# A change to a kernel

A Trainium2 kernel in raw Bass. Each change is traced through the code before it is run; then its result is given, and at the end why.

## The inputs

From the reference program:

~~~python
D_MODEL = 2048
BATCH = 1
SEQ = 256
DEPTH = 1
DEC_BATCH = 8
DEC_SEQ = 1
PAST_LEN = 2048
PAGE_SIZE = 128
S5_WIDTH = D_MODEL // 2
S5_GROUP = 16
S5_GROUPS = S5_WIDTH // S5_GROUP
S5_STATE = 64
HG_WIDTH = D_MODEL // 2
HG_HEAD_DIM = 128
HG_HEADS = HG_WIDTH // HG_HEAD_DIM
HG_CHUNK = 64
SPLIT_SIZES = (S5_WIDTH, HG_WIDTH, HG_WIDTH, HG_WIDTH, HG_WIDTH, D_MODEL, D_MODEL)
IN_COLS = sum(SPLIT_SIZES)
SPLIT_POINTS = tuple(np.cumsum(SPLIT_SIZES)[:-1].tolist())
N_GROUPS = 4
EXPERTS_PER_GROUP = 8
N_EXPERTS = N_GROUPS * EXPERTS_PER_GROUP
TOP_K = 2
D_EXPERT = 256
PLE_DIM = 256
DEEPNORM_ALPHA = (2 * DEPTH) ** 0.25
DEEPNORM_BETA = (8 * DEPTH) ** -0.25
LN_EPS = 1e-5
RMS_EPS = 1e-6
DT_MIN = 1e-3
DT_MAX = 1e-1
kernel_name = "s5_hgrn2_gated_parallel_hiermoe_decoder_step"
F32 = jnp.float32
~~~

The reference program's inputs, by name, type and shape:

~~~text
x_prompt: float32 [1, 256, 2048]
x_sample: float32 [8, 1, 2048]
p_prompt: float32 [1, 1, 256, 256]
p_sample: float32 [1, 8, 1, 256]
state_s5_re: float32 [1, 8, 64, 64]
state_s5_im: float32 [1, 8, 64, 64]
state_hgrn: float32 [1, 8, 8, 128, 128]
w_in: float32 [1, 2048, 9216]
s5_lambda_re: float32 [1, 64, 64]
s5_lambda_im: float32 [1, 64, 64]
s5_log_dt: float32 [1, 64]
s5_b_re: float32 [1, 64, 64, 16]
s5_b_im: float32 [1, 64, 64, 16]
s5_c_re: float32 [1, 64, 16, 64]
s5_c_im: float32 [1, 64, 16, 64]
s5_d: float32 [1, 1024]
s5_w_glu: float32 [1, 1024, 1024]
hg_lower_bounds: float32 [1, 1024]
hg_norm_gain: float32 [1, 128]
w_branch_a: float32 [1, 1024, 2048]
w_branch_b: float32 [1, 1024, 2048]
w_out: float32 [1, 2048, 2048]
ln1_gain: float32 [1, 2048]
ln1_bias: float32 [1, 2048]
w_group_router: float32 [1, 2048, 4]
b_group_router: float32 [1, 4]
w_expert_router: float32 [1, 2048, 32]
b_expert_router: float32 [1, 32]
w_exp_gate: float32 [1, 32, 2048, 256]
w_exp_up: float32 [1, 32, 2048, 256]
w_exp_down: float32 [1, 32, 256, 2048]
w_ple_proj: float32 [1, 256, 2048]
w_ple_gate: float32 [1, 2048, 2048]
ln2_gain: float32 [1, 2048]
ln2_bias: float32 [1, 2048]
~~~

## The kernel

This version passes the check below. Parts that the changes do not touch are left out, as marked.

~~~python
from contextlib import ExitStack
import numpy as np
import concourse.bass as bass
from concourse import mybir
F32 = mybir.dt.float32
F32R = mybir.dt.float32r
I32 = mybir.dt.int32
U32 = mybir.dt.uint32
ALU = mybir.AluOpType
ACT = mybir.ActivationFunctionType
AX_X = mybir.AxisListType.X
P = 128
D = 2048
# ... lines 14 to 24 left out
NEXP = GROUPS * EPG
# ... lines 26 to 28 left out
FIXED = 8
WIDE = 12
PAIRS = [[2 * g, 2 * g + 1] for g in range(NEXP // 2)]
QUADS = [[WIDE + 4 * g + i for i in range(4)] for g in range((NEXP - WIDE) // 4)]
PLANS = [[[0, 1, 2, 3], [4, 5, 6, 7]] + QUADS[:2] + PAIRS[4:6] + QUADS[2:]] + [PAIRS] * 4
BLOCKS = [[[0, 1], [2, 3], [4, 5], [6, 7], [8]]] + [[[2 * b, 2 * b + 1] for b in range(len(PAIRS) // 2)]] * 4
# ... lines 35 to 40 left out
TOK = [(0, 128), (128, 128), (256, 8)]
# ... lines 42 to 73 left out
def build(nc, t, outs):
# ... lines 75 to 78 left out
    R_Z = R_XT + KD * NT * 4
# ... lines 80 to 83 left out
    R_AR = R_HI + RH * 8192
    assert R_AR + 59776 <= end
    used_const = [R_CONST]
    def at(name, off, shape, dt=F32):
        return nc.alloc_sbuf_tensor_at(name, shape, dt, offset=off)
# ... lines 89 to 96 left out
    ident = const("ident", [P, 128])
# ... lines 98 to 104 left out
    masks_at = used_const[0]
# ... lines 106 to 126 left out
    U = at("U", R_Z, [P, KW, NT])
    Q = at("Q", R_Z + ZSZ, [P, KW, NT])
    FG = at("FG", R_Z + 2 * ZSZ, [P, KW, NT])
    IV = at("IV", R_Z + 3 * ZSZ, [P, KW, NT])
    G = at("G", R_Z + 4 * ZSZ, [P, KW, NT])
# ... lines 132 to 141 left out
    BBT = at("BBT", R_AR + 32768, [P, 2, KW, 128])
    CT = at("CT", R_AR + 40960, [P, 2, KW, 128])
# ... lines 144 to 201 left out
    atok = at("atok", R_Z, [P, 3, D])
# ... lines 203 to 209 left out
    outh = at("outh", R_AR + 16384, [P, 2, 512], F32R)
    outl = at("outl", R_AR + 20480, [P, 2, 512], F32R)
    Xg = at("Xg", R_Z + 24576, [P, KD, 256])
    mslot = [at(f"mslot{n}", off, [P, 2048]) for n, off in enumerate(
        [R_GAB + 8192 * q for q in range(4)] + [R_RAW + 8192 * q for q in range(4)] + [R_HI, R_HI + 8192] +
        [R_Z + 8192 * (q + 1) for q in range(EXTRA)])]
    gsil = at("gsil", masks_at, [P, FE])
    hid = at("hid", masks_at + 1024, [P, FE])
    hidT = at("hidT", masks_at + 2048, [P, 2, 128])
    combg = at("combg", masks_at + 3072, [P, 2])
    ln2 = at("ln2", R_Z + 24576, [P, 2, D])
    ln2row = at("ln2row", finT_at, [16, 256])
    rowhi = at("rowhi", xs_at, [16, 256], F32R)
    rowlo = at("rowlo", xs_at + 1024, [16, 256], F32R)
    pick = at("pick", fin_at, [16, 16], F32R)
    ynorm = at("ynorm", R_GAB, [P, 3, D])
# ... lines 226 to 282 left out
    with ExitStack() as ctx:
        def sem(name):
            return ctx.enter_context(nc.semaphore(name))
        bank = [ctx.enter_context(nc.psum_tensor(f"bank{n}", [P, 512], F32)) for n in range(8)]
# ... lines 287 to 296 left out
        acc_read = [sem(f"bank{m}_read") for m in range(4)]
        sig_ready = sem("sigmoid_ready")
        misc_ready = sem("side_bank_ready")
        misc_read = {b: sem(f"side_bank{b}_read") for b in range(8)}
# ... lines 301 to 321 left out
        h_fin, h_done = sem("hg_final"), sem("hg_done")
        hpre, stat_done = sem("h_pre_ready"), sem("stats_taken")
        ln_var, ln_sq, ln_nmr = sem("variance"), sem("deviation"), sem("ln_scalars")
        gained = sem("gained")
# ... lines 326 to 331 stand in the diff
        r_exp, r_exp2 = sem("group_exp"), sem("expert_exp")
        gm_neg, e_diff = sem("group_max"), sem("expert_diff")
        comb_ready = sem("weights_ready")
        oh_ready, sel_ready, flag_ready = sem("groups_chosen"), sem("selection_ready"), sem("flag_ready")
# ... lines 336 to 342 left out
        out_high, out_low = sem("expert_out_high"), sem("expert_out_low")
# ... lines 344 to 363 left out
        for tau in range(NST):
            s5_at.setdefault(int(s5_time(tau) + 1e-6), []).append(tau)
        S5_END = int(s5_time(NST - 1)) + 1
        fin_at = {}
        for i in range(NST // 2):
            fin_at.setdefault(min(int(s5_time(2 * i + 1) + 1.5), S5_END), []).append(i)
        s5_pe = {}
        for i in range(NST // 2):
            events = [(s5_time(2 * i) - 0.5, "in", i)]
            if i < NST // 2 - 1:
                events.append((s5_time(2 * i + 2) + 0.25, "out", i))
            for when, what, pair in events:
                s5_pe.setdefault(int(4 * when + 1e-6), []).append((when, what, pair))
        hg_at = {}
        steps = [(at_, p) for p, at_ in enumerate([0, 1, 1.75, 2.5, 3.25, 4, 4.75, 5.25, 5.75, 6.25])]
        for hh in range(HG):
            steps += [(6.5 + 0.75 * hh, ("outer", hh)), (7.0 + 0.75 * hh, ("sample", hh)),
                      (7.5 + 0.75 * hh, ("turn", hh))]
        steps += [(10.0, "mean"), (10.5, "norm")]
        hg_quarter = {}
        for hg in range(2):
            for at_, p in sorted(steps, key=lambda x: x[0]):
                when = S5_END + 1 + (at_ + 11 * hg) * (N_GLU - S5_END - 1) / 22
                hg_at.setdefault(int(when), []).append((hg, p))
                hg_quarter[hg, p] = int(4 * when) % 4
        misc = {}
        uses = {b: 0 for b in range(8)}
        first_group = [sum(len(p) for p in PLANS[:rnd]) for rnd in range(len(PLANS))]
        first_block = [sum(len(b) for b in BLOCKS[:rnd]) for rnd in range(len(BLOCKS))]
        def block_of(rnd, g):
            for blk, groups in enumerate(BLOCKS[rnd]):
                if g in groups:
                    return blk, groups.index(g), g == groups[-1]
# ... lines 397 to 400 left out
        def ple_places(cb, kqs):
            for kq in kqs:
                m_at["pg", cb, kq] = len(m_size)
                m_size.append(16)
            if 3 in kqs:
                m_at["pp", cb] = len(m_size)
                m_size.append(16)
        def pieces(rnd, g):
            return ((0, 2), (2, 3), (3, 4)) if (rnd, g) == (0, len(PLANS[0]) - 1) else ((0, 2), (2, 4))
        def down_places(rnd, g):
            for h in range(len(pieces(rnd, g))):
                for i in range(len(PLANS[rnd][g])):
                    m_at["d", rnd, g, h, i] = len(m_size)
                    m_size.append(16)
        for rnd, plan in enumerate(PLANS):
            for g, experts in enumerate(plan):
                for s in range(4):
                    for i in range(len(experts)):
                        m_at["g", rnd, g, s, i] = len(m_size)
                        m_size.append(32)
# ... lines 421 to 427 left out
        def m_landed(eng, c):
            eng.wait_ge(m_land[lane(c)], sum(m_size[x] for x in range(c + 1) if lane(x) == lane(c)))
        def gate_up_done(eng, rnd, g):
            eng.wait_ge(m_used, m_at["g", rnd, g, 3, len(PLANS[rnd][g]) - 1] + 1)
# ... lines 432 to 437 stand in the diff
            return x.rearrange("p (k f) -> p k f", k=KD)
        def by_feature(x):
            return x.rearrange("p (k f) -> p f k", k=KD)
        def side_read(eng, name):
            n, b, use = misc[name]
            eng.wait_ge(misc_read[b], use)
        def summed(eng, blk, m):
            if m < 3:
                eng.wait_ge(acc_ready, 3 * blk + m + 1)
                return
            for b0, n0, kqs in ((BLK_O, N_O, 4), (BLK_BA, N_BA, 2), (BLK_BB, N_BB, 2),
                                (BLK_GLU, N_GLU, 2), (BLK_IN, N_IN, 4)):
                if blk >= b0:
                    eng.wait_ge(chunk_used, n0 + kqs * (blk - b0 + 1))
# ... lines 452 to 454 left out
        def _(pe):
            ring = [0, 1, 2, 3, 4, 5, 6, 7]
            def side(name):
                b = ring[0]
                ring.append(ring.pop(0))
                uses[b] += 1
                misc[name] = (len(misc), b, uses[b])
                if uses[b] > 1:
                    pe.wait_ge(misc_read[b], uses[b] - 1)
                return bank[b]
            def stored(name):
                side_read(pe, name)
            def mm(out, w, x, start, stop):
                return nc.tensor.matmul(out, w, x, start=start, stop=stop)
# ... lines 469 to 473 left out
            for k in range(KD):
# ... lines 475 to 477 left out
                for tt, (t0, tn) in enumerate(TOK):
                    last = nc.tensor.transpose(b[:, t0:t0 + tn], xtok[0:tn, tt, k * 128:(k + 1) * 128],
                                               ident[0:tn, 0:tn])
                last.then_inc(misc_ready, 1)
            ring[:] = [4, 5, 6, 7]
            for b in range(4):
                pe.wait_ge(misc_read[b], uses[b])
            def dense_chunk(n, blk, nk, kq, last_kq, xh, xl, xraw, slot, hslot, ahead=None):
                for m in range(4):
# ... lines 487 to 490 left out
                    for k in range(nk):
                        cols = slice(k * 512 + m * 128, k * 512 + (m + 1) * 128)
                        first, stop = kq == 0 and k == 0, last_kq and k == nk - 1
                        kx = kq * nk + k
                        if xh is None:
                            ins = mm(bank[m][:, 0:NT], raw[:, slot, cols], xraw[:, kx], first, stop)
                        else:
                            ins = mm3(bank[m][:, 0:NT], hi[:, hslot, cols], lo[:, slot, cols],
# ... lines 499 to 502 left out
            def s5_in(i):
                if i >= 1:
                    pe.wait_ge(bu_read, 2 * i)
                for ri in range(2):
                    for tau in (2 * i, 2 * i + 1):
                        k, j = divmod(tau, 4)
                        rows = slice(32 * j, 32 * j + 32)
                        last = mm(bank[4 + tau % 2][:, ri * T:(ri + 1) * T], BBT[rows, ri, k, :],
# ... lines 511 to 535 left out
            def hgrn(hg, p):
                H0 = hg * HG
                what, hh = p if isinstance(p, tuple) else (p, None)
                if p == 0:
                    if hg:
                        ring[:] = [6, 7]
                        for b in (4, 5):
                            pe.wait_ge(misc_read[b], uses[b])
# ... lines 544 to 556 left out
                if p in range(8):
# ... lines 558 to 561 left out
                    for hp in range(2):
# ... lines 563 to 565 left out
                        for q in range(4):
                            hh, c = 2 * hp + q // 2, q % 2
                            cs = slice(c * 128, (c + 1) * 128)
# ... lines 569 to 601 left out
                if what == "sample":
# ... lines 603 to 609 left out
                    for s in range(NB):
                        rows = slice(32 * (s % 4), 32 * (s % 4) + 32)
# ... lines 612 to 635 left out
            for c in range(N_GLU):
# ... lines 637 to 676 left out
                if c == 11:
                    ring[:] = [6, 7]
                    for b in (4, 5):
                        pe.wait_ge(misc_read[b], uses[b])
# ... lines 681 to 728 left out
            pe.wait_ge(misc_read[7], uses[7])
# ... lines 730 to 772 left out
            def fixed_counts():
                b = side("fixed")
                pe.wait_ge(oh_ready, 2)
                for tt, (t0, tn) in enumerate(TOK):
                    cs = slice(tt * FIXED, (tt + 1) * FIXED)
# ... lines 778 to 783 left out
            def counts():
                b = side("rank")
                pe.wait_ge(oh_ready, 3)
                for tt, (t0, tn) in enumerate(TOK):
                    cs = slice(tt * NEXP, (tt + 1) * NEXP)
# ... lines 789 to 794 left out
            downs = [0]
            ples = [0]
            def banks_free(m):
                if downs[0]:
                    pe.wait_ge(out_low, 4 * downs[0] - 3 + m)
# ... lines 800 to 817 left out
            def ple_projection(cb):
                c = m_at["pp", cb]
                m_landed(pe, c)
                for m in range(4):
                    pe.wait_ge(ple_sig, 4 * cb + m + 1)
                    for k in range(2):
                        last = mm(bank[m][:, 0:NT], mslot[lane(c)][:, k * 512 + m * 128:k * 512 + (m + 1) * 128],
# ... lines 825 to 829 left out
            def ple_tokens(cb):
                pe.wait_ge(ple_mul, 4 * cb + 4)
                for tt, (t0, tn) in enumerate(TOK):
                    b = side(("ple", cb, tt))
                    for q in range(4):
                        last = nc.tensor.transpose(b[0:tn, q * 128:(q + 1) * 128], plebuf[:, q, t0:t0 + tn],
                                                   ident[:, :])
                    last.then_inc(misc_ready, 1)
            stored("p0")
            stored("p1")
# ... lines 840 to 843 left out
            def rest(j):
                for tt, (t0, tn) in enumerate(TOK):
                    b = side(("rest", j, tt))
                    for q in range(4):
                        last = nc.tensor.transpose(b[0:tn, q * 128:(q + 1) * 128], HT[:, 4 * j + q, t0:t0 + tn],
                                                   ident[:, :])
                    last.then_inc(misc_ready, 1)
            def slots(rnd, g):
                ne = len(PLANS[rnd][g])
                blk, half, _ = block_of(rnd, g)
                cols, buf = slice(half * 128, (half + 1) * 128), blk % 2
                sel = [selm[:, buf, 0, cols].bitcast(F32), selm[:, buf, 1, cols].bitcast(F32),
                       sels[0:NB, buf, cols].bitcast(F32)]
                b = side(("st", rnd, g))
                for tt, (t0, tn) in enumerate(TOK):
                    last = nc.tensor.transpose(b[:, t0:t0 + tn], sel[tt], ident[0:tn, 0:tn])
# ... lines 860 to 862 left out
                for tt, (t0, tn) in enumerate(TOK):
                    e0 = PLANS[rnd][g][0]
# ... lines 865 to 881 left out
            def spread_scalars():
                pe.wait_ge(diag_ready, 1)
                for i in range(2):
                    b = side(("spread", i))
                    for tt, (t0, tn) in enumerate(TOK):
                        last = mm(b[:, t0:t0 + tn], ones[0:tn, :], diag[0:tn, i, t0:t0 + tn], True, True)
                    last.then_inc(misc_ready, 1)
            def scatter(rnd, g, nb):
                if nb == 0:
                    stored(("st", rnd, g))
                pe.wait_ge(out_low, 4 * (first_group[rnd] + g) + nb + 1)
                for tt, (t0, tn) in enumerate(TOK):
# ... lines 894 to 908 stand in the diff
                    mm(banks[tt][0:tn, :], SelT[:, g % 2, t0:t0 + tn], outl[:, nb % 2, :], False,
                       True).then_inc(misc_ready, 1)
            def gate_up(rnd, g, between):
                ne = len(PLANS[rnd][g])
                width = 128 // ne
                blk, place_in_block, _ = block_of(rnd, g)
                if place_in_block == 0 and (rnd, g) != (0, 0):
                    for u in range(5, 8):
                        stored(("ga", rnd, blk, u))
                if first_group[rnd] + g:
                    pe.wait_ge(hid_done, first_group[rnd] + g)
                else:
                    pe.wait_ge(misc_read[4], uses[4])
                for s in range(4):
                    slot = [m_at["g", rnd, g, s, i] for i in range(ne)]
                    if (rnd, g) == (0, 0):
                        for u in FIRST_GATHER[s]:
                            gather(0, 0, u)
                        stored(("ga", 0, 0, 2 * s))
                        stored(("ga", 0, 0, 2 * s + 1))
                    for i in range(ne):
                        m_landed(pe, slot[i])
                    for k in range(4):
                        kx = 4 * s + k
                        for i in range(ne):
                            rows = slice(width * i, width * (i + 1))
                            x = place_in_block * 128 + width * i
                            w = mslot[lane(slot[i])].rearrange("p (i k f) -> p k i f", k=4, i=2)
                            last = mm(bank[4][rows, :].rearrange("p (i f) -> p i f", i=2),
                                      Xg[:, kx, x:x + width], w[:, k], kx == 0, kx == 15)
# ... lines 939 to 952 stand in the diff
                    for nb in range(n0, n1):
                        banks_free(nb)
                        for j in range(2):
                            for i in range(ne):
                                rows = slice(width * i, width * (i + 1))
                                at_ = (j * (n1 - n0) + nb - n0) * 512
                                last = mm(bank[nb][rows, :], hidT[:, j, rows],
# ... lines 960 to 969 stand in the diff
                for j in range(2):
                    last = nc.tensor.transpose(b[:, j * 128:(j + 1) * 128], hid[:, j * 128:(j + 1) * 128],
                                               ident[:, :])
                last.then_inc(misc_ready, 1)
            def expert_round(rnd):
                groups = len(PLANS[rnd])
                if rnd == 0:
                    ring[:] = [5, 6, 7]
# ... lines 978 to 980 left out
                for g in range(groups):
                    nxt = next_block(rnd, g)
                    def between(s):
                        if g >= 2 and s < 2:
                            scatter(rnd, g - 2, 2 * s)
                            scatter(rnd, g - 2, 2 * s + 1)
# ... lines 987 to 997 left out
                        if (rnd, g, s) == (0, groups - 1, 3):
                            norm_rows(0)
                        if rnd == 0 and g in PLE_AT:
                            for kq in PLE_SLICE.get(s, ()):
                                ple_gate(PLE_AT[g], kq)
# ... lines 1003 to 1008 stand in the diff
                        ple_tokens(PLE_AT[g])
# ... lines 1010 to 1019 stand in the diff
                    b = side(("row", again, r))
                    for q in range(2):
                        one = pick[:, 2 * r + q:2 * r + q + 1].to_broadcast([16, 128])
                        mm(b[:, q * 256:(q + 1) * 256], one, rowhi[:, :], True, False)
                        last = mm(b[:, q * 256:(q + 1) * 256], one, rowlo[:, :], False, True)
# ... lines 1025 to 1028 left out
                pe.wait_ge(f_spread, again + 1)
                mm(b[:, 0:2], ssel[:, :], sscal[:, :], True, True).then_inc(misc_ready, 1)
            expert_round(0)
            spread_sample_scalars(0)
# ... lines 1033 to 1038 stand in the diff
                spread_sample_scalars(1)
        @block.sync
        def _(sp):
            cc = t["consts"]
# ... lines 1043 to 1058 left out
            sp.dma_start(ident[:, :], cc[:, C_ID:C_ID + 128]).then_inc(s_id, 16)
            for i, cs in enumerate((slice(0, D // 4), slice(D // 4, D // 2), slice(D // 2, D))):
                sp.dma_start(xtok[:, 0:2, cs], t["x_prompt"][0][:, cs].rearrange("(t p) d -> p t d", p=P)).then_inc(
                    s_x[i], 32)
                sp.dma_start(xtok[0:NB, 2, cs], t["x_sample"].rearrange("b a d -> (b a) d")[:, cs]).then_inc(
# ... lines 1064 to 1101 left out
            def expert_round(rnd):
                plan = PLANS[rnd]
# ... lines 1104 to 1107 left out
                def gate_up_load(g, s):
                    for i in range(len(plan[g])):
                        c = m_at["g", rnd, g, s, i]
                        slot_free(c)
                        for half, name in enumerate(("w_exp_gate", "w_exp_up")):
                            src = t[name][0, expert(g, i)].rearrange("o (p k) f -> p (o k) f", p=P)
                            dst = mslot[lane(c)][:, 1024 * half:1024 * (half + 1)]
                            sp.dma_start(dst.rearrange("p (k f) -> p k f", k=4),
                                         src[:, 4 * s:4 * s + 4, :]).then_inc(m_land[lane(c)], 16)
                def down_load(g):
                    for h, (n0, n1) in enumerate(pieces(rnd, g)):
                        for i in range(len(plan[g])):
# ... lines 1120 to 1122 left out
                            dst = mslot[lane(c)][:, 0:1024 * (n1 - n0)]
# ... lines 1124 to 1138 left out
            def store_rows(again):
                sp.wait_ge(f_turned, again + 1)
                sp.dma_start(srows[:, :], atok[0:NB, 2, :]).then_inc(f_small, 16)
                for tt, (t0, tn) in enumerate(TOK[0:2]):
                    dst = outs[0][0, t0:t0 + tn, :]
                    for half in range(2):
                        cs = slice(1024 * half, 1024 * (half + 1))
                        sp.wait_ge(f_out, 5 * again + 2 * tt + half + 1)
                        sp.dma_start(dst[:, cs], ynorm[0:tn, tt, cs]).then_inc(y_out, 16)
# ... lines 1148 to 1160 left out
        def _(pool):
# ... lines 1162 to 1195 left out
            for h in range(HEADS):
# ... lines 1197 to 1199 left out
                if h + 2 < HEADS:
                    pool.wait_ge(misc_ready, misc[("os", hg, hh)][0] + 1)
# ... lines 1202 to 1231 left out
            for tt in range(3):
                nc.gpsimd.memset(atok[:, tt, :], 0.0).then_inc(zeroed, 1)
# ... lines 1234 to 1236 left out
            pool.wait_ge(misc_ready, misc["ple", 3, 2][0] + 1)
# ... lines 1238 to 1243 left out
        def _(act):
            def side(name):
                n, b, use = misc[name]
                act.wait_ge(misc_ready, n + 1)
                return bank[b], misc_read[b]
            for k in range(KD):
                b, read = side(("x", k))
                nc.scalar.activation(XH[:, k, :], b[:, 0:NT], ACT.Copy).then_inc(xh_done, 1)
            act.wait_ge(landed[0], 16)
            for half in range(2):
                cs = slice(1024 * half, 1024 * (half + 1))
                nc.scalar.activation(hi[:, 0, cs], raw[:, 0, cs], ACT.Copy).then_inc((hi_first, hi_done)[half], 1)
            act.wait_ge(s_par, 48)
            nc.scalar.activation(dtn[:, :], dtn[:, :], ACT.Exp).then_inc(dt_exp, 1)
            def high(n):
# ... lines 1259 to 1263 left out
                nc.scalar.activation(hi[:, s % RH, :], raw[:, n % RD, :], ACT.Copy).then_inc(hi_done, 1)
            def hgrn(hg, p):
                what, hh = p if isinstance(p, tuple) else (p, None)
                if p == 0:
                    for c in range(2):
                        b, read = side(("v", hg, c))
                        nc.scalar.activation(vtok[:, c].rearrange("p h v -> p (h v)"), b[:, :],
                                             ACT.Copy).then_inc(read, 1)
                    act.wait_ge(h_zero, 2)
                    for name, dst, quads in (("sv", svq, (0, 64)), ("sk", skq, (0, 32))):
                        b, read = side((name, hg))
                        for r0 in quads:
                            nc.scalar.activation(dst[r0:r0 + NB, :], b[0:NB, :], ACT.Copy).then_inc(h_kvh, 1)
                if p == 8:
                    for c in range(2):
                        b, read = side(("k", hg, c))
                        nc.scalar.activation(ktok[:, c].rearrange("p h v -> p (h v)"), b[:, :],
                                             ACT.Copy).then_inc(read, 1)
                if p == 9:
                    b, read = side(("S", hg, 0))
                    nc.scalar.activation(S0[:, :, :].rearrange("p h v -> p (h v)"), b[:, :],
                                         ACT.Copy).then_inc(read, 1)
                if what == "sample":
# ... lines 1287 to 1290 left out
                    nc.scalar.activation(osam[:, hh % 2, :], b[:, 0:256], ACT.Copy).then_inc(read, 1)
# ... lines 1292 to 1299 left out
            def bulk(xh, xraw, ready):
                act.wait_ge(*ready)
                nc.scalar.activation(xh, xraw, ACT.Copy).then_inc(a_hi, 1)
            for c in range(N_GLU):
# ... lines 1304 to 1316 left out
                if c == 5 or c == 6:
                    for ri in range(2):
                        for half in range(2):
                            b, read = side((c, ri, half))
                            dst = (BBT, CT)[c - 5][:, ri, half * 4:half * 4 + 4, :].rearrange("p k n -> p (k n)")
                            nc.scalar.activation(dst, b[:, :], ACT.Copy,
                                                 scale=-1.0 if c == 6 and ri else 1.0).then_inc(read, 1)
                if c == 7:
                    b, read = side("s")
                    nc.scalar.activation(sT[:, :, :].rearrange("p r n -> p (r n)"), b[:, :], ACT.Copy).then_inc(
                        read, 1)
                for i in fin_at.get(c, []):
                    act.wait_ge(xt_ready, 2 * i + 2)
                    nc.scalar.activation(fin[:, :, 2 * i:2 * i + 2],
                                         xpair[i % 2][:, :, :, T - 1].rearrange("p t r -> p r t"),
                                         ACT.Copy).then_inc(fin_read, 1)
# ... lines 1333 to 1343 left out
                if c % 4 == 3:
                    for m in range(4):
# ... lines 1346 to 1353 left out
                        dst = (U, Q, FG, IV, G)[z][:, j] if z < 5 else (
                            GA[:, J - 5 * KW] if J < 5 * KW + KD else GB[:, J - 5 * KW - KD])
                        func = {0: ACT.Copy, 1: ACT.Silu, 3: ACT.Copy, 4: ACT.Silu}
                        nc.scalar.activation(dst, src, func[z] if z in func else ACT.Sigmoid).then_inc(
                            acc_read[m], 1)
            bulk(YBH[:, :, :], G[:, :, :], (h_done, 1))
            for n in range(N_GLU, N_END):
# ... lines 1361 to 1368 left out
                if n < N_BB and n % 2 == 1:
                    blk, b0 = (n - N_GLU) // 2, BLK_GLU
                    for m in range(4):
# ... lines 1372 to 1374 left out
                        nc.scalar.activation(sigtmp[:, k % 2, :], bank[m][:, 0:NT], ACT.Sigmoid).then_inc(
                            sig_ready, 1)
                if n == N_O:
                    for k in range(2):
                        b, read = side(f"p{k}")
                        nc.scalar.activation(pT[:, k, :], b[:, 0:NT], ACT.Copy).then_inc(read, 1)
                def to_htok(j):
                    for tt, (t0, tn) in enumerate(TOK):
                        b, read = side(("h", j, tt))
                        act.wait_ge(stat_done, 3 * j + tt + 1)
                        nc.scalar.activation(by_feature(htok[0:tn, tt, :])[:, 32 * j:32 * j + 32, :],
                                             b[0:tn, :].rearrange("p (f k) -> p f k", k=KD),
                                             ACT.Copy).then_inc(read, 1)
# ... lines 1388 to 1392 left out
                if n == N_END - 1:
                    to_htok(3)
                    act.wait_ge(logT_done, 1)
                    nc.scalar.activation(logT[:, :], bank[7][0:36, 0:NT], ACT.Copy).then_inc(logT_read, 1)
# ... lines 1397 to 1399 left out
                    for n, tt in enumerate(NORM_ORDER):
                        tn = TOK[tt][1]
# ... lines 1402 to 1404 left out
                        if n == 0:
                            act.wait_ge(norm_act, 1)
                            act.wait_ge(zeroed, 1)
                            nc.scalar.activation(hS[0:NB], by_k(htok[0:NB, 2, :]), ACT.Copy).then_inc(h_high, 1)
            for half in range(2):
                ks = slice(8 * half, 8 * half + 8)
                for tt in range(2):
                    act.wait_ge(norm_act, 2 + tt)
                    nc.scalar.activation(hH[:, tt, ks], by_k(htok[:, tt, :])[:, ks], ACT.Copy).then_inc(h_high, 1)
# ... lines 1414 to 1424 left out
            def ple_sigmoid(cb):
                if cb:
                    act.wait_ge(misc_ready, misc["ple", cb - 1, 2][0] + 1)
                for m in range(4):
# ... lines 1429 to 1432 left out
                    nc.scalar.activation(plebuf[:, m, :], bank[m][:, 0:NT], ACT.Sigmoid).then_inc(ple_sig, 1)
            def slots(rnd, g):
                b, read = side(("st", rnd, g))
                nc.scalar.activation(SelT[:, g % 2, :], b[:, 0:NT], ACT.Copy).then_inc(read, 1)
                b, read = side(("cg", rnd, g))
                ne = len(PLANS[rnd][g])
                width = 128 // ne
                for i in range(ne):
                    rows = slice(width * i, width * (i + 1))
                    last = nc.scalar.activation(combg[rows, g % 2:g % 2 + 1], b[rows, i:i + 1], ACT.Copy)
                last.then_inc(read, 1)
            def gather(rnd, blk, u):
                b, read = side(("ga", rnd, blk, u))
                n = 128 * len(BLOCKS[rnd][blk])
                for k in range(2 * u, 2 * u + 2):
                    cs = slice(k % 2 * 256, k % 2 * 256 + n)
                    last = nc.scalar.activation(Xg[:, k, 0:n], b[:, cs], ACT.Identity, bias=ln1[:, 1, k:k + 1],
                                                scale=ln1[:, 0, k:k + 1])
# ... lines 1451 to 1457 stand in the diff
                        act.wait_ge(misc_ready, misc[("sc", *group_before(rnd, g), nb + 2, 2)][0] + 1)
                    else:
                        act.wait_ge(sel_ready, 2)
                    nc.scalar.activation(outh[:, nb % 2, :], bank[nb][:, :], ACT.Copy).then_inc(out_high, 1)
            def copy_sums(g, nb):
                for tt, (t0, tn) in enumerate(TOK):
# ... lines 1464 to 1478 stand in the diff
            def turn(rnd, g):
                b, read = side(("hid", rnd, g))
                nc.scalar.activation(hidT[:, :, :].rearrange("p j s -> p (j s)"), b[:, 0:256], ACT.Copy).then_inc(
                    read, 1)
            def expert_round(rnd):
                groups = len(PLANS[rnd])
                if rnd == 1:
                    act.wait_ge(f_out, 5)
                for u in range(8):
                    gather(rnd, 0, u)
                for g in range(groups):
                    nxt = next_block(rnd, g)
                    early = 6 if nxt is not None else 0
                    if (rnd, g) == (0, groups - 1):
                        act.wait_ge(ln2_ld, 32)
                        act.wait_ge(misc_ready, misc["ple", 3, 2][0] + 1)
                        nc.scalar.activation(pick[:, :], ident[0:16, 0:16], ACT.Copy)
                        nc.scalar.activation(rowhi[:, :], ln2row[:, :], ACT.Copy).then_inc(row_high, 1)
                    if g >= 2:
                        store(rnd, g - 2)
# ... lines 1499 to 1504 left out
                    if (rnd, g) == (0, groups - 1):
                        norm_rows(0)
                    for u in range(early, 8 if nxt is not None else early):
                        gather(rnd, nxt, u)
                    if rnd == 0 and g in PLE_AT:
# ... lines 1510 to 1519 stand in the diff
                    if r == 0:
                        gate_up_done(act, *((4, len(PLANS[4]) - 1) if again else (0, len(PLANS[0]) - 1)))
                    nc.scalar.activation(ln2[:, r // 4, (r % 4) * 512:(r % 4 + 1) * 512], b[:, :],
                                         ACT.Copy).then_inc(read, 1)
# ... lines 1524 to 1531 left out
            with act.If(more > 0):
                for rnd in range(1, len(PLANS)):
# ... lines 1534 to 1537 left out
        def _(dve):
# ... lines 1539 to 1546 left out
            def side(name):
                n, b, use = misc[name]
                dve.wait_ge(misc_ready, n + 1)
                return bank[b], misc_read[b]
# ... lines 1551 to 1560 left out
            for half in range(2):
                cs = slice(1024 * half, 1024 * (half + 1))
                dve.wait_ge((hi_first, hi_done)[half], 1)
                v.tensor_tensor(lo[:, 0, cs], raw[:, 0, cs], hi[:, 0, cs].bitcast(F32),
# ... lines 1565 to 1635 left out
            def output_matrix():
# ... lines 1637 to 1639 left out
                for ri in range(2):
                    dst = yblk[:, ri].rearrange("p t c -> p (t c)").rearrange("p (k g n) -> p k g n", g=2, n=64)
# ... lines 1642 to 1644 left out
            def last_powers(i, steps):
# ... lines 1646 to 1650 left out
                dst, x, y, op = ((Pr, cr, ci, ALU.subtract), (Pi, ci, cr, ALU.add))[i]
# ... lines 1652 to 1789 left out
            def scores(hg, i):
                for hp in range(2):
# ... lines 1792 to 1797 left out
                    v.copy_predicated(
                        Sc[:, 2 * hp:2 * hp + 2].rearrange("p h c t -> p (h c) t"),
                        masks[:, i, :].bitcast(U32).unsqueeze(1).to_broadcast([P, 4, 128]),
                        bank[4 + n % 2][:, :].rearrange("p (q t) -> p q t", q=4)).then_inc(h_scread, 1)
            def spread(hg, hh):
                if hh == 0:
                    side_read(dve, ("sv", hg))
                else:
                    dve.wait_ge(misc_ready, misc["ou", hg, hh - 1, 1][0] + 1)
# ... lines 1807 to 2115 left out
            def select(rnd, blk):
                plan = PLANS[rnd]
                groups = BLOCKS[rnd][blk]
                if blk >= 2:
                    dve.wait_ge(misc_ready, misc["cg", rnd, BLOCKS[rnd][blk - 2][-1]][0] + 1)
# ... lines 2121 to 2142 left out
            for n in range(N_GLU, N_END):
# ... lines 2144 to 2167 left out
                if N_BB <= n < N_BA and n % 2 == 1:
                    for m in range(4):
                        J = 4 * ((n - N_BB) // 2) + m
                        summed(dve, BLK_BB + J // 4, m)
                        v.tensor_tensor(GB[:, J, :], bank[m][:, 0:NT], GB[:, J, :], ALU.mult).then_inc(
                            acc_read[m], 1)
                if N_BA <= n < N_O and n % 2 == 1:
                    blk = (n - N_BA) // 2
                    for m in range(4):
                        J = 4 * blk + m
                        summed(dve, BLK_BA + blk, m)
                        v.tensor_tensor(GA[:, J, :], bank[m][:, 0:NT], GA[:, J, :], ALU.mult).then_inc(
# ... lines 2180 to 2186 left out
                if N_O <= n and (n - N_O) % 4 == 3:
                    for m in range(4):
                        J = n - N_O - 3 + m
                        summed(dve, BLK_O + J // 4, m)
                        v.scalar_tensor_tensor(out=XT[:, J, :], in0=XT[:, J, :], scalar=ALPHA,
                                               in1=bank[m][:, 0:NT], op0=ALU.mult, op1=ALU.add).then_inc(
# ... lines 2193 to 2271 left out
            def ple_product(cb):
                for m in range(4):
# ... lines 2274 to 2277 left out
                    v.tensor_tensor(plebuf[:, m, :], bank[m][:, 0:NT], plebuf[:, m, :], ALU.mult).then_inc(
                        ple_mul, 1)
            def ple_add(cb):
                for tt, (t0, tn) in enumerate(TOK):
                    b, read = side(("ple", cb, tt))
                    cs = slice(cb * 512, (cb + 1) * 512)
                    v.tensor_tensor(atok[0:tn, tt, cs], atok[0:tn, tt, cs], b[0:tn, :], ALU.add).then_inc(read, 1)
# ... lines 2285 to 2290 left out
            def rest(j):
                for tt, (t0, tn) in enumerate(TOK):
                    b, read = side(("rest", j, tt))
                    x = atok[0:tn, tt, j * 512:(j + 1) * 512]
# ... lines 2295 to 2299 left out
            def scatter(rnd, g, nb):
                for tt, (t0, tn) in enumerate(TOK):
                    b, read = side(("sc", rnd, g, nb, tt))
                    cs = slice(nb * 512, (nb + 1) * 512)
                    v.tensor_tensor(atok[0:tn, tt, cs], atok[0:tn, tt, cs], b[0:tn, :], ALU.add).then_inc(read, 1)
                if nb == 3:
                    for tt in range(3):
                        side_read(dve, ("sc", rnd, g, nb, tt))
            def store(rnd, g, nb):
                dve.wait_ge(out_high, 4 * (first_group[rnd] + g) + nb + 1)
                v.tensor_tensor(outl[:, nb % 2, :], bank[nb][:, :], outh[:, nb % 2, :].bitcast(F32),
                                ALU.subtract).then_inc(out_low, 1)
            def give_back(rnd, g, more=False):
                store(rnd, g, 0)
                store(rnd, g, 1)
                scatter(rnd, g, 0)
                store(rnd, g, 2)
                scatter(rnd, g, 1)
                if more:
                    rest(0)
                store(rnd, g, 3)
                scatter(rnd, g, 2)
                scatter(rnd, g, 3)
                if more:
                    for j in range(1, 4):
                        rest(j)
            def hidden(rnd, g):
                dve.wait_ge(silu_done, first_group[rnd] + g + 1)
                side_read(dve, ("cg", rnd, g))
                v.scalar_tensor_tensor(out=hid[:, :], in0=bank[4][:, FE:2 * FE], scalar=combg[:, g % 2:g % 2 + 1],
                                       in1=gsil[:, :], op0=ALU.mult, op1=ALU.mult).then_inc(hid_done, 1)
            def expert_round(rnd):
                groups = len(PLANS[rnd])
                if rnd:
                    for tt, (t0, tn) in enumerate(TOK):
                        for cs, taken in ((slice(0, FIXED), 64 if rnd > 1 else 32), (slice(FIXED, WIDE), 64),
                                          (slice(WIDE, NEXP), 64 if rnd > 1 else 32)):
                            link(v.tensor_scalar(rank[0:tn, tt, cs], rank[0:tn, tt, cs], -float(taken), None,
                                                 ALU.add))
                    settle()
                    dve.wait_ge(misc_ready, misc["cg", rnd - 1, len(PLANS[rnd - 1]) - 1][0] + 1)
                    select(rnd, 0)
                    select(rnd, 1)
                for g in range(groups):
                    if (rnd, g) == (0, 1):
                        dve.wait_ge(zeroed, 6)
                    if (rnd, g) == (0, groups - 1):
# ... lines 2347 to 2349 left out
                    if g >= 2:
                        give_back(rnd, g - 2, (rnd, g) == (0, REST_AT))
                    hidden(rnd, g)
                    if (rnd, g) == (0, 0):
                        features()
                    nxt = next_block(rnd, g)
                    if nxt is not None and nxt + 1 < len(BLOCKS[rnd]):
                        select(rnd, nxt + 1)
# ... lines 2358 to 2367 stand in the diff
            def final_link(ins):
                done[0] += 1
                ins.then_inc(tail, 1)
            def last_statistics(g, nb):
                for tt, (t0, tn) in enumerate(TOK):
                    side_read(dve, ("sc", 0, g, nb, tt))
                    final_link(v.bn_stats(stats[0:tn, tt, nb, :], atok[0:tn, tt, nb * 512:(nb + 1) * 512]))
            def row_statistics(nb):
                for tt, (t0, tn) in enumerate(TOK):
                    final_link(v.bn_stats(stats[0:tn, tt, nb, :], atok[0:tn, tt, nb * 512:(nb + 1) * 512]))
# ... lines 2378 to 2388 stand in the diff
                dve.wait_ge(tail, done[0])
                for tt, (t0, tn) in enumerate(TOK):
                    final_link(v.bn_aggr(mv[0:tn, tt, :], stats[0:tn, tt, :, :].rearrange("p a b -> p (a b)")))
                dve.wait_ge(tail, done[0])
                for tt, (t0, tn) in enumerate(TOK):
# ... lines 2394 to 2399 left out
                dve.wait_ge(tail, done[0])
# ... lines 2401 to 2404 left out
                for tt, (t0, tn) in enumerate(TOK[0:2]):
                    for step in range(2):
                        for half in range(2):
                            cs = slice(1024 * half, 1024 * (half + 1))
                            if step == 0:
                                v.scalar_tensor_tensor(out=ynorm[0:tn, tt, cs], in0=atok[0:tn, tt, cs],
                                                       scalar=mv[0:tn, tt, 0:1], in1=ln2[0:tn, 0, cs],
                                                       op0=ALU.subtract, op1=ALU.mult).then_inc(gained, 1)
                            else:
                                dve.wait_ge(gained, 5 * again + 2 * tt + half + 1)
                                v.scalar_tensor_tensor(out=ynorm[0:tn, tt, cs], in0=ynorm[0:tn, tt, cs],
                                                       scalar=rstd[0:tn, tt:tt + 1], in1=ln2[0:tn, 1, cs],
# ... lines 2417 to 2431 left out
            with dve.If(more > 0):
                for rnd in range(1, len(PLANS)):
# ... lines 2434 to 2436 left out
                dve.wait_ge(tail, done[0])
# ... lines 2438 to 2446 left out
def kernel(**inputs):
# ... lines 2448 to 2455 left out
    outs = [nc.dram_tensor(f"out_{i}", shape, F32, kind="ExternalOutput").ap() for i, shape in enumerate(_OUTS)]
# ... lines 2457 to 2459 left out
~~~

## The check

Each version is built for the chip and then run in the instruction-level simulator with its race detector on. The run must end, and the outputs must be finite and agree with the reference within bounds. A version can fail by a data race, a semaphore race, a deadlock, NaN or inf, wrong values, a read of memory that it has not written, or a refusal by the build. The simulator fills memory that was never written with NaN and refuses most reads of bytes that still belong to an earlier tile.

## Change 1, to the kernel above

~~~diff
--- before.py
+++ after.py
@@ -326,6 +326,7 @@
         f_spread, f_turned, f_small = sem("sample_scalars_ready"), sem("sample_rows_spread"), sem("sample_rows_stored")
         f_vecs = sem("spread_gain_and_bias_loaded")
         norm_act = sem("normalized")
+        part_down = sem("first_block_of_piece_summed")
         w_gained, diag_ready = sem("router_weights_scaled"), sem("diagonals_ready")
         ht_mul, ht_done = sem("features_normalized"), sem("features_ready")
         logT_done, logT_read = sem("logits_summed"), sem("logits_copied")
@@ -432,6 +433,14 @@
         def down_done(eng, rnd, g, nb):
             h = [i for i, (n0, n1) in enumerate(pieces(rnd, g)) if n0 <= nb < n1][0]
             eng.wait_ge(m_used, m_at["d", rnd, g, h, len(PLANS[rnd][g]) - 1] + 1)
+        def early_part(rnd, g, nb):
+            return (rnd, nb) == (0, 0) and g >= len(PLANS[0]) - 2 or (rnd, g, nb) == (0, len(PLANS[0]) - 2, 2)
+        def late_down_done(eng, g, nb):
+            last = len(PLANS[0]) - 1
+            if early_part(0, g, nb):
+                eng.wait_ge(part_down, {(last - 1, 0): 1, (last - 1, 2): 2, (last, 0): 3}[g, nb])
+            else:
+                down_done(eng, 0, g, nb)
         def group_before(rnd, g):
             return (rnd, g - 1) if g else (rnd - 1, len(PLANS[rnd - 1]) - 1)
         def by_k(x):
@@ -894,15 +903,20 @@
                     b = side(("sc", rnd, g, nb, tt))
                     mm(b[0:tn, :], SelT[:, g % 2, t0:t0 + tn], outh[:, nb % 2, :], True, False)
                     mm(b[0:tn, :], SelT[:, g % 2, t0:t0 + tn], outl[:, nb % 2, :], False, True).then_inc(misc_ready, 1)
+            late = []
+            def last_sums(g):
+                cs = slice(3 * 512, 4 * 512)
+                pe.wait_ge(out_low, 4 * g + 2)
+                ring[:] = [0, 1] + ring
+                for tt, (t0, tn) in enumerate(TOK):
+                    late.append(side(("sc", 0, g, 3, tt)))
+                    stored(("sc", 0, g - 1, 3, tt))
+                    mm(late[tt][0:tn, :], ident[0:tn, 0:tn], atok[0:tn, tt, cs], True, False)
             def last_scatter(g, nb):
-                cs = slice(nb * 512, (nb + 1) * 512)
-                if nb == 0:
-                    stored(("st", 0, g))
-                banks = []
-                for tt, (t0, tn) in enumerate(TOK):
-                    banks.append(side(("sc", 0, g, nb, tt)))
-                    stored(("sc", 0, g - 1, nb, tt))
-                    mm(banks[tt][0:tn, :], ident[0:tn, 0:tn], atok[0:tn, tt, cs], True, False)
+                if nb < 3:
+                    scatter(0, g, nb)
+                    return
+                banks = late
                 pe.wait_ge(out_low, 4 * g + nb + 1)
                 for tt, (t0, tn) in enumerate(TOK):
                     mm(banks[tt][0:tn, :], SelT[:, g % 2, t0:t0 + tn], outh[:, nb % 2, :], False, False)
@@ -939,14 +953,16 @@
                             if k == 3:
                                 last.then_inc(m_used, 1)
                     between(s)
-            def down(rnd, g, after=None):
+            def down(rnd, g, after=None, hold=False):
                 ne = len(PLANS[rnd][g])
                 width = 128 // ne
                 stored(("hid", rnd, g))
                 for h, (n0, n1) in enumerate(pieces(rnd, g)):
                     if after is not None and h:
-                        for nb in range(*pieces(rnd, g)[h - 1]):
+                        for nb in ((0, 1), (0,), (1, 2))[h if hold else 0]:
                             after(nb)
+                        if hold and h == 2:
+                            last_sums(g)
                     slot = [m_at["d", rnd, g, h, i] for i in range(ne)]
                     for i in range(ne):
                         m_landed(pe, slot[i])
@@ -960,10 +976,12 @@
                                           mslot[lane(slot[i])][:, at_:at_ + 512], j == 0, j == 1)
                                 if nb == n1 - 1 and j == 1:
                                     last.then_inc(m_used, 1)
+                        if early_part(rnd, g, nb):
+                            last.then_inc(part_down, 1)
+                downs[0] += 1
                 if after is not None:
-                    for nb in range(*pieces(rnd, g)[-1]):
+                    for nb in range(3 if hold else 2, 4):
                         after(nb)
-                downs[0] += 1
             def turn(rnd, g):
                 b = side(("hid", rnd, g))
                 pe.wait_ge(hid_done, first_group[rnd] + g + 1)
@@ -1003,6 +1021,12 @@
                             if s == 3:
                                 ple_projection(PLE_AT[g])
                     gate_up(rnd, g, between)
+                    if (rnd, g) == (0, groups - 1):
+                        turn(rnd, g)
+                        ring.append(4)
+                        down(rnd, g - 1, lambda nb: scatter(rnd, groups - 2, nb))
+                        down(rnd, g, lambda nb: last_scatter(groups - 1, nb), hold=True)
+                        return
                     if g:
                         down(rnd, g - 1)
                     if rnd == 0 and g in PLE_AT:
@@ -1010,10 +1034,7 @@
                     turn(rnd, g)
                 for nb in range(4):
                     scatter(rnd, groups - 2, nb)
-                if rnd:
-                    down(rnd, groups - 1, lambda nb: scatter(rnd, groups - 1, nb))
-                else:
-                    down(rnd, groups - 1, lambda nb: last_scatter(groups - 1, nb))
+                down(rnd, groups - 1, lambda nb: scatter(rnd, groups - 1, nb))
             def norm_rows(again):
                 pe.wait_ge(row_low, 1)
                 for r in range(8):
@@ -1033,6 +1054,9 @@
             pe.wait_ge(flag_ready, 1)
             more = pe.value_load(flag[0:1, 0:1], min_val=0, max_val=1)
             with pe.If(more > 0):
+                ring[:] = [5, 6, 7]
+                for b in (0, 1, 4):
+                    pe.wait_ge(misc_read[b], uses[b])
                 for rnd in range(1, len(PLANS)):
                     expert_round(rnd)
                 norm_rows(1)
@@ -1451,7 +1475,10 @@
                 last.then_inc(read, 1)
             def store(rnd, g):
                 for nb in range(4):
-                    down_done(act, rnd, g, nb)
+                    if rnd == 0:
+                        late_down_done(act, g, nb)
+                    else:
+                        down_done(act, rnd, g, nb)
                     if nb >= 2:
                         act.wait_ge(misc_ready, misc["sc", rnd, g, nb - 2, 2][0] + 1)
                     elif first_group[rnd] + g:
@@ -1464,15 +1491,6 @@
                     b, read = side(("sc", 0, g, nb, tt))
                     nc.scalar.activation(atok[0:tn, tt, nb * 512:(nb + 1) * 512], b[0:tn, :],
                                          ACT.Copy).then_inc(read, 1)
-            def last_store(g):
-                for nb in range(4):
-                    down_done(act, 0, g, nb)
-                    if nb < 2:
-                        act.wait_ge(misc_ready, misc["sc", 0, g - 1, nb + 2, 2][0] + 1)
-                    nc.scalar.activation(outh[:, nb % 2, :], bank[nb][:, :], ACT.Copy).then_inc(out_high, 1)
-                    if nb:
-                        for done in ((0, 1) if nb == 1 else (nb,)):
-                            copy_sums(g, done)
             def silu(rnd, g):
                 gate_up_done(act, rnd, g)
                 nc.scalar.activation(gsil[:, :], bank[4][:, 0:FE], ACT.Silu).then_inc(silu_done, 1)
@@ -1510,10 +1528,9 @@
                         ple_sigmoid(PLE_AT[g])
                     turn(rnd, g)
                 store(rnd, groups - 2)
-                if rnd:
-                    store(rnd, groups - 1)
-                else:
-                    last_store(groups - 1)
+                store(rnd, groups - 1)
+                if rnd == 0:
+                    copy_sums(groups - 1, 3)
             def norm_rows(again):
                 for r in range(8):
                     b, read = side(("row", again, r))
@@ -2358,10 +2375,18 @@
                     if rnd == 0 and g in PLE_AT:
                         ple_product(PLE_AT[g])
                         ple_add(PLE_AT[g])
-                give_back(rnd, groups - 2)
                 if rnd == 0:
+                    for nb in (0, 1):
+                        store(0, groups - 2, nb)
+                    for nb in (0, 1):
+                        scatter(0, groups - 2, nb)
+                    for nb in (2, 3):
+                        store(0, groups - 2, nb)
+                    for nb in (2, 3):
+                        scatter(0, groups - 2, nb)
                     last_give_back(groups - 1)
                 else:
+                    give_back(rnd, groups - 2)
                     give_back(rnd, groups - 1)
             tail = sem("final_chain")
             done = [0]
@@ -2378,11 +2403,14 @@
             def last_give_back(g):
                 store(0, g, 0)
                 store(0, g, 1)
+                scatter(0, g, 0)
                 last_statistics(g, 0)
+                store(0, g, 2)
+                scatter(0, g, 1)
+                scatter(0, g, 2)
                 last_statistics(g, 1)
-                store(0, g, 2)
+                store(0, g, 3)
                 last_statistics(g, 2)
-                store(0, g, 3)
                 last_statistics(g, 3)
                 v.memset(told, 0.0).then_inc(f_turned, 1)
             def final_norm(again):
~~~

### Trace

1. Hunks in order.
   - Semaphore `part_down` is new.
   - `early_part` and `late_down_done` are new wait helpers on `part_down` and `m_used`.
   - `last_sums` seeds three banks from `atok` columns 1536:2048, with banks 0 and 1 pushed into the ring. `last_scatter` handles only nb 3 that way.
   - `down` gains `hold`, a different schedule of `after`, the `part_down` increments and an earlier `downs[0] += 1`.
   - For the last group of round 0, PE now issues `turn(8)`, `ring.append(4)`, `down(7)`, `down(8)`. The tail is reduced to rounds 1 to 4.
   - The `If` resets the ring and waits on banks 0, 1 and 4.
   - On ACT, `store` uses `late_down_done` in round 0; `last_store` is removed and only `copy_sums(8, 3)` remains.
   - On DVE, group 7 is given back in a new order, and `last_give_back` now adds nb 0 to 2 itself.

2. Sizes. `PLANS[0]` has 2 + 2 + 2 + 3 = 9 groups, so `groups - 1` is 8. Groups 7 and 8 are quads. `pieces(0, 7)` is ((0,2),(2,4)) and `pieces(0, 8)` is ((0,2),(2,3),(3,4)).

3. `part_down`. Do the three increments match the waits? `early_part` holds for (7,0), (7,2) and (8,0). PE issues these in that order, and matmuls complete in program order by the Trainium skill's TensorE page, so values 1, 2, 3 are unambiguous. The `m_used` increment sits on nb 1 and nb 3 for group 7 and on nb 1, 2 and 3 for group 8, so no instruction carries both increments.

4. `down(7)` with `hold` False. At h = 1, `((0, 1), (0,), (1, 2))[0]` gives scatters 0 and 1, and after the loop `range(2, 4)` gives 2 and 3. Scatter (7,0) waits `out_low` 29. DVE reaches it through `store(0, 7, 0)`, whose `out_high` needs ACT's `store`, which waits `part_down` 1 and the group 6 scatter. PE has already issued both, so there is no cycle. ACT's nb 2 waits for scatter (7,0), which PE issued before nb 2 of the down. DVE's stores 0, 1, then scatters 0, 1, then stores 2, 3 follow the same order.

5. `down(8)` with `hold`. At h = 1 scatter 0 runs; at h = 2 scatters 1 and 2, then `last_sums(8)`; after the loop nb 3. `banks_free(0)` waits `out_low` 4·8 − 3 = 29, the store of (7,0), and bank 3 waits 32. The early increment of `downs[0]` does not alter these, because no `after` call reads it.

6. Banks 0 and 1 in `last_sums`. Could they still hold down results of group 8? `pe.wait_ge(out_low, 4 * g + 2)` is 34, which is DVE's subtract of (8,1). That reads bank 1 after `outh` was made, and (8,0) came earlier on the same semaphore. Both readers are finished. Bank 3, where the last piece writes, is not in that ring prefix; the third side bank comes from the 4-to-7 ring.

7. Bank 4 in the ring. Its last contents are group 8's gate and up sums. ACT reads them in `silu`, and DVE in `hidden` after `silu_done`; PE's `turn(8)` waits `pe.wait_ge(hid_done, first_group[rnd] + g + 1)`, which is 9. So the later side use finds both readers done.

8. Moved block on PE: who reads what `turn(8)` leads to being overwritten? Formerly the loop ran `gate_up(8)`, `down(rnd, g - 1)`, then `turn(rnd, g)`. The ACT partner is `nc.scalar.activation(hidT[:, :, :]...)`, which writes all of `hidT`. The buffer is `at("hidT", masks_at + 2048, [P, 2, 128])`: 1024 bytes, with `combg` directly behind at +3072, so there is one copy and no `g % 2`.

9. What kept ACT from overwriting group 7's `hidT` before? `turn` on ACT starts with `side(("hid", rnd, g))`, that is `misc_ready` reaching the transposes of group g. Those transposes stood behind every matmul of `down(g - 1)` on PE's in-order queue. A middle trip, g = 4: PE issues `down(3)`, then `turn(4)`, so the increment implies the reads of group 3 are finished.

10. Last trip, g = 8, in the new order. PE issues gate_up(8), the two transposes of `turn(8)` with `.then_inc(misc_ready, 1)`, and only then `down(7)`. `down(7)` starts with `stored(("hid", 0, 7))`, which asks only that ACT's copy of group 7 has occurred, and that was true long ago. It then reads `hidT[:, j, rows]` for nb 0 to 3.

11. ACT at g = 8 runs `store(0, 6)`, the unprinted lines, `norm_rows(0)`, then `turn(0, 8)`, and only afterwards `store(0, 7)`, which waits on `part_down`. Its copy of group 8 into `hidT` needs only `misc_ready` from transposes that now precede `down(7)`. Does any line order the copy after `down(7)`? `hid_done` and `silu_done` concern gate_up(8). `norm_rows(0)` waits `gate_up_done` of group 8. The printed `turn` has no `down_done`. So nothing holds the copy back.

12. The reverse order is not enforced either: PE's first down matmuls wait only on group 7's copy, landed weights and `out_low` from 25. So ACT writes and PE reads the same 1024 bytes per partition unordered. Engines synchronise only through semaphores by the Trainium skill's big-picture page. If the copy lands first, group 7 is multiplied with group 8's hidden values, so the numbers would be wrong as well. Lines 1499 to 1504 are left out, but the changed order is only in printed code, and ACT has no added wait there.

13. Remaining places. The seed in `last_sums` reads `atok` after `stored(("sc", 0, 7, 3, tt))`, which DVE's scatter (7,3) satisfies. `last_statistics(8, 3)` waits on ACT's `copy_sums`. In the `If`, all uses of banks 0, 1 and 4 are awaited before the ring is reset. These close.

14. Weighing. No deadlock appears in the wait chains, and the new semaphore is consistent. The fault is the single-buffered `hidT`: ACT's group 8 copy against PE's group 7 down matmuls, with the old order removed and no wait put in its place. It should be met in every run through the end of round 0, and the detector should report it as unordered access before the outputs are compared. Wrong values come second.

Verdict before the run: it fails with a data race (chance of passing: 4 in 100).

### Result

The version failed with a data race.

~~~text
RaceCondition: Single-core race (core 0)
READ(hidT_164) without proper synchronization with prior op WRITE(hidT_164) which is Activation instruction #514, but this READ is only synchronized with Activation instructions through #511.
Prior Instruction I-26533 : ACT Activation wait:S[side_bank_ready]>=307 out=[dt.float32@hidT_164_set:[[256, 128], [1, 256]]] in=[dt.float32@bank7_set:[[512, 128], [1, 256]], 0, 1, 0] func=ActivationFunctionType.Copy  update:S[side_bank7_read]++1
Current Instruction I-8192 :  PE Matmult wait:S[ple_multiplied]>=13 out=[dt.float32@bank0_set:[[512, 32], [1, 512]]] in=[dt.float32@mslot4_154_set:[[2048, 128], [1, 512]], dt.float32@hidT_164_set:[[256, 128], [1, 32]]] start_tensor_calc=True stop_tensor_calc=False tile_size=(128, 32) tile_position=(0, 0) 
  F
~~~

## Trying a fix

Steps 10 to 12 found it: write I-26533 (ACT #514) is group 8's `hidT` copy, read I-8192 is `down(7)`'s first matmul, synchronized only through #511. Group 8 needs its own bytes; `gsil`, dead after `hidden(8)`, supplies them and keeps the early `turn(8)`.

~~~diff
--- before.py
+++ after.py
@@ -442,4 +442,8 @@
             else:
                 down_done(eng, 0, g, nb)
+        def hid_turned(rnd, g):
+            if (rnd, g) == (0, len(PLANS[0]) - 1):
+                return gsil[:, :]
+            return hidT[:, :, :].rearrange("p j s -> p (j s)")
         def group_before(rnd, g):
             return (rnd, g - 1) if g else (rnd - 1, len(PLANS[rnd - 1]) - 1)
@@ -973,5 +977,6 @@
                                 rows = slice(width * i, width * (i + 1))
                                 at_ = (j * (n1 - n0) + nb - n0) * 512
-                                last = mm(bank[nb][rows, :], hidT[:, j, rows],
+                                h0 = j * 128 + width * i
+                                last = mm(bank[nb][rows, :], hid_turned(rnd, g)[:, h0:h0 + width],
                                           mslot[lane(slot[i])][:, at_:at_ + 512], j == 0, j == 1)
                                 if nb == n1 - 1 and j == 1:
@@ -1497,5 +1502,5 @@
             def turn(rnd, g):
                 b, read = side(("hid", rnd, g))
-                nc.scalar.activation(hidT[:, :, :].rearrange("p j s -> p (j s)"), b[:, 0:256], ACT.Copy).then_inc(
+                nc.scalar.activation(hid_turned(rnd, g), b[:, 0:256], ACT.Copy).then_inc(
                     read, 1)
             def expert_round(rnd):
~~~

`turn(8)` waits `hid_done` 9 before its transposes, so ACT's copy follows DVE's last read of `gsil`. The next `silu` waits through `m_used` for matmuls behind `down(8)`. Both arrays hold 1024 bytes per partition, so no space is added. The remaining risks are a left-out use of those bytes and a fault in the new bank or give-back order that the first message hid; the printed waits there close, so passing is likely. Chance of passing: 83 in 100.

The patched version passed the check.

The passing run confirms that group 8's hidden values may use the bytes of `gsil`, and it bears out the order of the banks and of the give-back in the simulator, though the patched version was not run on a chip. The patch cures the fault. It adds no wait and gives up no part of the change. Every printed use of `hidT` goes through `hid_turned`, and the code shows no other place to mend.

## Why change 1 failed

The rule is that engines synchronize only through semaphores, by the Trainium skill's big-picture page. PE's queue order used to protect `hidT`: the transposes whose `misc_ready` count ACT awaits stood behind the previous group's reads. A chip could be harmed too, since group 7 may be multiplied by group 8's values (not run).

The trace in hindsight. Steps 8 to 12 decided it. The first result settles that the two accesses it names are unordered; which of these two lands first on a chip stays open.

Step 12 is false in "wait only on group 7's copy, landed weights and `out_low` from 25": the message shows the down matmul waiting on `ple_multiplied` too. That wait does not order it after ACT's copy, so the step's conclusion holds. Step 13 has one order reversed, without effect: the `If` resets the ring first and then waits on banks 0, 1 and 4.

Recounted: 9 groups, 34 for `4 * g + 2` at g = 8, 29 for (7,0), 1024 bytes for `hidT`. Step 12 set aside the left-out lines 1499 to 1504 on ACT; the message shows that no wait there orders the pair.

To carry over. When a producer step on an in-order queue is moved ahead of the previous group's reads, check each single-buffered tile its partner engine refills, since the old queue position may have been the only write-after-read order.
